# A change to a kernel

A Trainium2 kernel in raw Bass. Each change is traced through the code before it is run; then its result is given, and at the end why.

## The inputs

From the reference program:

~~~python
D_MODEL = 1024
BATCH = 1
SEQ = 512
DEPTH = 1
N_MIXERS = 4
QBLOCK = 128
NORM_EPS = 1e-6
NEG_BIG = -1e30
F32 = jnp.float32
DA_HEADS = 8
DA_HEAD_DIM = 64
DA_IN_WIDTH = 3 * DA_HEADS * 2 * DA_HEAD_DIM
NSA_HEADS = 16
NSA_KV_GROUPS = 2
NSA_HEAD_DIM = 64
NSA_QBLOCK = 64
CMP_BLOCK = 32
CMP_STRIDE = 16
CMP_HIDDEN = 256
SEL_BLOCK = 64
N_SELECT = 8
WINDOW = 512
NSA_IN_WIDTH = NSA_HEADS * NSA_HEAD_DIM + 6 * NSA_KV_GROUPS * NSA_HEAD_DIM + 3 * NSA_HEADS
GDN_HEADS = 8
GDN_HEAD_DIM = 128
GDN_CHUNK = 64
GDN_IN_WIDTH = 4 * GDN_HEADS * GDN_HEAD_DIM + 2 * GDN_HEADS
CONV_WIDTH = 4
LRU_WIDTH = D_MODEL
LRU_BLOCKS = 4
LRU_C = 8.0
N_GROUPS = 4
EXPERTS_PER_GROUP = 4
N_EXPERTS = N_GROUPS * EXPERTS_PER_GROUP
TOP_K_IN_GROUP = 2
D_EXPERT = 512
DEPTH_2 = 2
CHUNK = 64
HEAD_DIM = 64
ROPE_THETA = 10000.0
EPS = 1e-6
NEG = -1e30
A_HEADS = 8
IDX_HEADS = 4
IDX_DIM = 64
IDX_TOPK_MAX = 256
B_HEADS = 8
B_PAST_CHUNKS = 8
B_REL_CLIP = 256
C_HEADS = 8
D_HEADS = 8
D_KV_HEADS = 2
def setup_inputs(seed=0):
    out = dict(first_inputs(seed))
    for name, value in second_inputs(seed + 1).items():
        if name != "x":
            out[name + "_2"] = value
    return out
def setup_inputs(seed=0):
    import zlib
    import numpy as np
    out = dict(_drawn_inputs(seed))
    spreads = {}
    factors = {'da_q_norm': 3.175,
     'da_k_norm': 2.86,
     'da_lambda_k2': 5.115,
     'moe_b_group': 3.511,
     'moe_b_router': 16.874,
     'idx_k_ln_b_2': 45.192,
     'sinks_2': 37.552,
     'ffn_conv_b_2': 8.668,
     'norm_ffn': 3.338,
     'norm_mix_g_2': 3.858,
     'idx_k_ln_g_2': 8.0,
     'rel_bias_2': 4.61}
    for name, (base, spread) in spreads.items():
        noise = np.random.default_rng([zlib.crc32(name.encode()), seed]).standard_normal(out[name].shape)
        drawn = base * np.exp(spread * noise) if base else spread * noise
        out[name] = jnp.asarray(drawn.astype(out[name].dtype))
    for name, factor in factors.items():
        out[name] = (out[name] * factor).astype(out[name].dtype)
    return out
~~~

## The kernel

This version passes the check below. Parts that the changes do not touch are left out, as marked.

~~~python
from contextlib import ExitStack
import numpy as np
import concourse.bass as bass
from concourse import mybir
F32 = mybir.dt.float32
F32R = mybir.dt.float32r
I32 = mybir.dt.int32
U32 = mybir.dt.uint32
ALU = mybir.AluOpType
ACT = mybir.ActivationFunctionType
AX_X = mybir.AxisListType.X
P = 128
T = 512
D = 1024
DC = D // P
TT = T // P
# ... lines 17 to 97 left out
def emit_wait(eng, sem, value):
    if isinstance(value, int) and value <= 0:
        return
    eng.wait_ge(sem, value)
# ... lines 102 to 109 left out
class Stage(ExitStack):
# ... lines 111 to 113 left out
    def sem(self, name):
        s = self.nc.alloc_semaphore(f"{self.name}_{name}")
        self.sems.append(s)
        return s
    def dma_sem(self, name):
        return self.nc.alloc_semaphore(f"{self.name}_{name}")
    def __exit__(self, *exc):
        if exc[0] is None:
            nums = sorted(s.num for s in self.sems)
            first = 0
            for n in range(1, len(nums) + 1):
                if n == len(nums) or nums[n] != nums[n - 1] + 1:
                    self.nc.gpsimd.sem_clear(range(nums[first], nums[n - 1] + 1))
                    first = n
# ... lines 128 to 130 left out
class Chip:
    def __init__(self, nc, ctx, a):
        self.nc, self.ctx, self.a = nc, ctx, a
        def sb(name, shape, dt=F32):
# ... lines 135 to 144 left out
    def product(self, out, w, x, start, stop):
        (wh, wl), (xh, xl) = w, x
        mm = self.nc.tensor.matmul
        mm(out, wh, xh, start=start, stop=False)
        mm(out, wh, xl, start=False, stop=False)
        return mm(out, wl, xh, start=False, stop=stop)
# ... lines 151 to 153 left out
    def p(self, name, i=0, n=None):
        x, y = PARAMS[name]
        return self.param[:, x + i:(y if n is None else x + i + n)]
    def bank(self, i):
        return self.ps[:, i, :]
class Place:
    def __init__(self, nc, at, prefix=""):
        self.nc, self.at, self.prefix = nc, (at + 31) // 32 * 32, prefix
    def __call__(self, name, shape, dt=F32):
        n = 4
        for x in shape[1:]:
            n *= x
        t = self.nc.alloc_sbuf_tensor_at(self.prefix + name, shape, dt, offset=self.at)
        self.at += (n + 31) // 32 * 32
        return t
class Ring:
# ... lines 170 to 172 left out
        self.high = [place(f"{name}_wh{s}", [P, DC, P], F32R) for s in range(3)]
        self.low = [place(f"{name}_wl{s}", [P, DC, P], F32R) for s in range(3)]
        self.landed, self.rounded, self.split, self.used = (
            [st.sem(f"{n}{s}") for s in range(3)] for n in ("landed", "rounded", "split", "used"))
    def load(self, sp, i):
        s, n = i % 3, i // 3
        src = self.jobs[i]
        emit_wait(sp, self.split[s], n)
        sp.dma_start(self.slab[s][:, 0:src.shape[1], :], src).then_inc(self.landed[s], 16)
    def round(self, act, i):
        if i >= len(self.jobs):
            return
        s, n = i % 3, i // 3
        k = self.jobs[i].shape[1]
        act.wait_ge(self.landed[s], 16 * n + 16)
        emit_wait(act, self.used[s], n)
        self.c.nc.scalar.copy(self.high[s][:, 0:k, :], self.slab[s][:, 0:k, :]).then_inc(self.rounded[s], 1)
    def rest(self, pool, i):
        if i >= len(self.jobs):
            return
        s, n = i % 3, i // 3
        k = self.jobs[i].shape[1]
        pool.wait_ge(self.rounded[s], n + 1)
        self.c.nc.gpsimd.tensor_tensor(self.low[s][:, 0:k, :], self.slab[s][:, 0:k, :],
                                       self.high[s][:, 0:k, :].bitcast(F32), ALU.subtract).then_inc(self.split[s], 1)
# ... lines 198 to 206 left out
    def parts(self, pe, i):
        s = i % 3
        pe.wait_ge(self.split[s], i // 3 + 1)
        return self.high[s], self.low[s]
    def done(self, mm, i):
        mm.then_inc(self.used[i % 3], 1)
    def wait_used(self, eng, i):
        eng.wait_ge(self.used[i % 3], i // 3 + 1)
class Norms:
    def __init__(self, c, st, place):
        self.c = c
        self.rs, self.ssum, self.col = place("rs", [P, T]), place("ssum", [P, T]), place("rscol", [P, TT])
# ... lines 219 to 225 left out
    def low(self, dve, k, m, gain):
# ... lines 227 to 238 left out
    def high(self, act, k, m, gain):
# ... lines 240 to 242 left out
    def square(self, act, k, m, sqt):
        self.have(act, k, m)
        if m:
            emit_wait(act, self.summed, 7 * k + max(m - 2, 0))
        else:
            emit_wait(act, self.inverted, k)
# ... lines 249 to 260 left out
    def columns(self, pe, k):
        pe.wait_ge(self.inverted, k + 1)
        for tt in range(TT):
            mm = self.c.nc.tensor.matmul(self.c.ps[:, 7, 8 * tt:8 * tt + 1], self.rs[0:1, P * tt:P * tt + P],
                                         self.c.k("ones")[0:1, 0:1], start=True, stop=True)
        mm.then_inc(self.spread, 1)
    def keep_columns(self, dve, nth):
        dve.wait_ge(self.spread, nth + 1)
        self.c.nc.vector.tensor_copy(self.col[:, :], self.c.ps[:, 7, 0:8 * TT:8]).then_inc(self.col_ok, 1)
# ... lines 270 to 273 left out
ROPE, DIRECT = ("dsa", "sink"), ("rel", "forget")
FIRST = {"rel": 4, "dsa": 0, "forget": 0, "sink": 4}
class Pairs:
    def __init__(self, c, st, name, kinds, ring, j0, o0, norms, k, buf, biases, nth, select=None):
        self.c, self.kinds, self.ring, self.j0, self.o0, self.norms, self.k = c, kinds, ring, j0, o0, norms, k
# ... lines 279 to 299 stand in the diff
    def keys(kind, qt):
        return (128 * max(qt - 1, 0) if kind == "sink" else 0), 128 * (qt + 1)
# ... lines 302 to 323 left out
    def load_bias(self, sp, r):
# ... lines 325 to 327 left out
        emit_wait(sp, self.shifted, 8 * r)
# ... lines 329 to 336 left out
    def swap(self, sp, job):
        for r in range(4, 8):
            for i in self.parts(r)[:2]:
                if self.job(r, i) + 6 != job:
                    continue
                raw, swapped = self.buf["raw"], self.buf["swapped"]
                have, swap = ((self.q_raw, self.q_swap), (self.k_raw, self.k_swap))[i]
                sp.wait_ge(have, r - 3)
                emit_wait(sp, self.q_half2, r - 3 if i else r - 4)
                emit_wait(sp, self.k_half2, self.kv(r) - 4)
                for at in range(0, P, 32):
# ... lines 348 to 357 stand in the diff
    def gpsimd(self, pool):
        c, nc, ring, buf = self.c, self.c.nc, self.ring, self.buf
        def mask(r):
            kind, btile = self.kind(r), buf["btile"]
            if kind == "rel":
                pool.wait_ge(self.b_in, 16 * r + 16)
                for s in range(2):
                    d = btile[:, s, T - P:T]
                    nc.gpsimd.tensor_tensor(d, d, c.k("cmask"), ALU.add).then_inc(self.b_ok, 1)
            elif kind == "forget":
                pool.wait_ge(self.b_in, 64 * r + 64)
                for s in range(2):
                    for qt in range(TT):
                        d = btile[:, s, OFF[qt] + P * qt:OFF[qt] + P * qt + P]
                        nc.gpsimd.tensor_tensor(d, d, c.k("cband")[:, T - P:T], ALU.add).then_inc(self.b_ok, 1)
        def turn(r, i):
            swap, half2, ready = ((self.q_swap, self.q_half2, self.q_ok), (self.k_swap, self.k_half2, self.k_ok))[i]
            pool.wait_ge(swap, 64 * (r - 3))
            pool.wait_ge(ready, self.kv(r) if i else r)
# ... lines 377 to 390 stand in the diff
        o = (buf["o_high"], buf["o_low"])
        last = self.chunk(7)
        early = [i for i in range(DC) if i != last]
# ... lines 394 to 401 left out
        def turn(r, kind, g):
            for j in range(TT):
                if g:
                    pe.wait_ge(self.copied, 8 * (r - 1) + j + 1)
                for qt in range(j, min(TT, j + 2) if kind == "sink" else TT):
                    k0, _ = self.keys(kind, qt)
                    at = OFF[qt] + P * j - k0
# ... lines 409 to 415 stand in the diff
                    for g in range(2):
                        rows = slice(HD * g, HD * g + HD)
                        mm = nc.tensor.matmul(c.ps[rows, 7, P * j:T], v[:, j, rows], probT[:, g, j, P * j:T],
# ... lines 419 to 424 stand in the diff
                            rows = slice(HD * g, HD * g + HD)
                            mm = nc.tensor.matmul(c.ps[rows, 7, P * qt:P * qt + P], v[:, j, rows],
                                                  probT[:, g, j, P * qt:P * qt + P], start=(j == max(qt - 1, 0)),
                                                  stop=(j == qt))
            mm.then_inc(self.pv_done, 1)
# ... lines 430 to 439 stand in the diff
        for r in range(9):
# ... lines 441 to 449 stand in the diff
                if r == 1 and before_scores:
                    before_scores(pe)
                pe.wait_ge(self.q_ok, r)
                pe.wait_ge(self.k_ok, self.kv(r))
                scores(ka, ORDER if ka == "sink" else ORDER[:4])
            if go and r > 1:
                project(r, 0)
            if not go:
                pe.wait_ge(self.o_ok, 7)
# ... lines 459 to 464 left out
            if kv:
                project(r, 1)
            if not go:
                fill(1, early, True)
            if r == 0 and after_k:
                after_k(pe)
# ... lines 471 to 489 stand in the diff
        def finish(m, rest):
            pe.wait_ge(self.o_ok, 8)
            mm = ring.multiply(pe, self.o0 + m, c.bank(4 + m), o, [(j, j) for j in rest], False, True)
            ring.done(mm, self.o0 + m)
# ... lines 494 to 499 stand in the diff
        c, nc, ring, buf = self.c, self.c.nc, self.ring, self.buf
# ... lines 501 to 510 left out
        def copy_turned(r, kind, g):
            for j in range(TT):
                hi = min(T, P * (j + 2)) if kind == "sink" else T
                act.wait_ge(self.turned, 8 * (r - 1) + 4 * g + j + 1)
                nc.scalar.copy(probT[:, g, j, P * j:hi], c.ps[:, j, P * j:hi]).then_inc(self.copied, 1)
        def raw_out(r, i):
            ring.wait_used(act, self.job(r, i))
# ... lines 518 to 523 stand in the diff
            rope, kv = go and self.kind(r) in ROPE, go and not self.shared(r)
            if attend:
                exps(r, ka, ORDER if ka == "sink" else ORDER[:4])
            if rope:
# ... lines 528 to 533 stand in the diff
                ring.round(act, self.job(r, 0) + 3)
            if rope and kv:
# ... lines 536 to 538 left out
            if kv:
                ring.round(act, self.job(r, 1) + 3)
# ... lines 541 to 552 stand in the diff
    def vector(self, dve, after_q=None, after_k=None, last=None):
        c, nc, ring, buf, rs, col = self.c, self.c.nc, self.ring, self.buf, self.norms.rs, self.norms.col
        nmax, total, inv, esink, sink_u = (buf[n] for n in ("nmax", "total", "inv", "esink", "sink_u"))
        qT, kT, v, tmp, tmp2 = (buf[n] for n in ("qT", "kT", "v", "tmp", "tmp2"))
        def shift(r, kind, tiles, at):
            for t, (qt, s) in enumerate(tiles):
                i = COL[qt, s]
                dve.wait_ge(self.scored, 6 * (r - 1) + (6 if kind == "sink" else SCORED_AT[at + t]))
# ... lines 561 to 576 left out
        def direct(r, i):
            ring.wait_used(dve, self.job(r, i))
            emit_wait(dve, self.scored, 6 * r)
            dst = (qT, kT)[i]
            nc.vector.scalar_tensor_tensor(out=dst[:, :], in0=c.bank(4 + i), scalar=QK_SCALE if i == 0 else 1.0,
                                           in1=rs[:, :], op0=ALU.mult, op1=ALU.mult)\
              .then_inc((self.q_ok, self.k_ok)[i], 1)
        def rotated(r, i):
# ... lines 585 to 588 left out
            dve.wait_ge(self.rope_ok, 2)
            nc.vector.scalar_tensor_tensor(out=tmp[:, i, :], in0=c.bank(4 + i), scalar=QK_SCALE if i == 0 else 1.0,
                                           in1=buf["cosr"][:, :], op0=ALU.mult, op1=ALU.mult).then_inc(half, 1)
            dve.wait_ge(half, r - 3)
# ... lines 593 to 602 stand in the diff
                if ka == "dsa":
                    dve.wait_ge(self.select.marked, 6)
                if ka == "sink":
                    s0 = PARAMS["sinks"][0] + 2 * (r - 5)
                    pair = c.param[:, s0:s0 + 2]
                    nc.vector.tensor_copy(sink_u[:, :, 0], pair).then_inc(self.sink_ok, 1)
                    nc.vector.tensor_scalar(sink_u[:, :, 1], pair, -1.0, None, ALU.mult).then_inc(self.sink_ok, 1)
                    dve.wait_ge(self.sink_ok, 2 * (r - 4))
# ... lines 611 to 616 left out
                if go and not rope:
                    direct(r, 0)
                normalise(r, ka, ORDER[4:], 1)
            elif go and not rope:
                direct(r, 0)
# ... lines 622 to 628 stand in the diff
                self.select.top_keys(dve, r - 1, 0)
            if go and not rope:
# ... lines 631 to 633 left out
            if rope:
                rotated(r, 0)
                if kv:
# ... lines 637 to 647 stand in the diff
            if attend:
                dve.wait_ge(self.o_high, r)
                at = self.chunk(r - 1)
                nc.vector.tensor_tensor(buf["o_low"][:, at, :], c.bank(7), buf["o_high"][:, at, :].bitcast(F32),
                                        ALU.subtract).then_inc(self.o_ok, 1)
# ... lines 653 to 656 left out
class Back:
    def __init__(self, c, ring, j0, pieces, norms, k, gain, sqt, src, banks, done=None, base=0,
                 taps=None):
        self.c, self.ring, self.j0, self.pieces, self.norms, self.k = c, ring, j0, pieces, norms, k
        self.gain, self.sqt, self.src, self.banks, self.done, self.base = gain, sqt, src, banks, done, base
        self.taps = taps
    def job(self, m, a):
        return self.j0 + self.pieces * m + a
    def bank(self, m):
        return self.c.bank(self.banks[m % 3])
# ... lines 667 to 680 left out
    def vector(self, dve):
        for m in range(DC):
            self.ring.wait_used(dve, self.job(m, self.pieces - 1))
# ... lines 684 to 701 left out
class Up:
    def __init__(self, c, ring, layer, j0, norms, k, buf, sems):
        self.c, self.ring, self.layer, self.j0, self.norms, self.k, self.buf = c, ring, layer, j0, norms, k, buf
        self.evac, self.based, self.tap1, self.tap0, self.gated, self.multiplied, self.out_high, self.done = sems
        self.cw, self.cb = PARAMS["convw"][0] + layer * 2 * FC * 3, PARAMS["convb"][0] + layer * 2 * FC
    def weight(self, j, v, tap):
        at = self.cw + (j + v * FC) * 3 + tap
        return self.c.param[:, at:at + 1]
    def nth(self, j, v):
        return 2 * (FC * self.layer + j) + v
    def tensor(self, pe):
        c, ring = self.c, self.ring
# ... lines 714 to 730 left out
    def sum(self, j, v):
        return self.buf["acc"][:, 2 if v else j % 2, :]
    def scalar(self, act):
        c, nc, ring, hid = self.c, self.c.nc, self.ring, self.buf["hid_high"]
# ... lines 735 to 754 left out
    def vector(self, dve):
        c, nc, buf, ring, rs = self.c, self.c.nc, self.buf, self.ring, self.norms.rs
        dve.wait_ge(self.norms.inverted, self.k + 1)
        for j in range(FC):
# ... lines 759 to 775 left out
            dve.wait_ge(self.tap0, self.nth(j, 1) + 1)
            emit_wait(dve, self.done, jj - 1)
# ... lines 778 to 780 left out
            nc.vector.tensor_tensor(buf["hid_low"][:, j, :], c.bank(4 + j % 2), buf["hid_high"][:, j, :].bitcast(F32),
                                    ALU.subtract).then_inc(self.done, 1)
class Select:
    def __init__(self, c, st, ring, j0, norms, buf):
        self.c, self.ring, self.j0, self.norms, self.buf = c, ring, j0, norms, buf
        (self.w_in, self.w_high, self.w_ok, self.weighed) = (
            st.sem(f"sel_{n}") for n in ("w_in", "w_high", "w_ok", "weighed"))
    def begin(self, st, buf):
        self.buf.update(buf)
        (self.evac, self.meaned, self.step, self.sq, self.varred, self.rooted, self.rotated, self.ready, self.scored,
         self.reluded, self.accd, self.kready, self.logged, self.turned, self.taken, self.centred, self.wi_ok,
         self.half, self.scaled, self.marked) = (
             st.sem(f"sel_{n}") for n in (
# ... lines 794 to 798 left out
        c, ring, x, buf = self.c, self.ring, self.norms.x, self.buf
# ... lines 800 to 810 left out
    def tensor_weigh(self, pe):
        c, x, buf = self.c, self.norms.x, self.buf
        pe.wait_ge(self.w_ok, 1)
        for j in range(DC):
            mm = c.product(c.ps[0:4, 3, :], (buf["wwh"][:, j, :], buf["wwl"][:, j, :]),
                           (x[0][:, j, :], x[1][:, j, :]), j == 0, j == DC - 1)
# ... lines 817 to 823 stand in the diff
                                     c.k("ident")[0:4, 0:4])
        mm.then_inc(self.turned, 1)
        for m, i in enumerate((1, 2)):
            nc.tensor.matmul(c.bank(i), c.k("rot"), raw[:, i, :], start=True, stop=True).then_inc(self.rotated, 1)
        pe.wait_ge(self.norms.col_ok, 1)
# ... lines 829 to 839 left out
    def tensor_scores(self, pe):
        c, fin = self.c, self.buf["fin"]
        pe.wait_ge(self.ready, 3)
        pe.wait_ge(self.wi_ok, 1)
        for t, qt in enumerate((1, 2, 3)):
            for h in range(4):
# ... lines 846 to 848 left out
                c.nc.tensor.matmul(c.ps[:, h, 0:P * (qt + 1)], fin[hd, 1 + h // 2, P * qt:P * qt + P],
                                   fin[hd, 0, 0:P * (qt + 1)], start=True, stop=True).then_inc(self.scored, 1)
# ... lines 851 to 853 left out
        buf = self.buf
# ... lines 855 to 857 left out
        buf = self.buf
# ... lines 859 to 862 left out
        buf = self.buf
# ... lines 864 to 866 left out
        c, nc, buf = self.c, self.c.nc, self.buf
# ... lines 868 to 872 left out
        c, nc, buf = self.c, self.c.nc, self.buf
# ... lines 874 to 881 left out
        c, nc, buf, rs, ring = self.c, self.c.nc, self.buf, self.norms.rs, self.ring
# ... lines 883 to 885 left out
            nc.vector.tensor_tensor(buf["sraw"][:, i, :], c.bank(i), rs[:, :], ALU.mult).then_inc(self.evac, 1)
        dve.wait_ge(self.weighed, 1)
        nc.vector.tensor_tensor(buf["wiT"][0:4, :], c.ps[0:4, 3, :], rs[0:4, :], ALU.mult).then_inc(self.evac, 1)
    def vector_after_q(self, dve):
        c, nc, buf = self.c, self.c.nc, self.buf
        raw, tmp, fin, wi = (buf[n] for n in ("sraw", "stmp", "fin", "wi"))
# ... lines 892 to 903 left out
    def vector_after_k(self, dve):
        c, nc, buf = self.c, self.c.nc, self.buf
        raw, tmp, tmp2, fin = (buf[n] for n in ("sraw", "stmp", "stmp2", "fin"))
# ... lines 907 to 918 left out
    def vector_scores(self, dve):
        c, nc, buf = self.c, self.c.nc, self.buf
        wi, rel, selb = buf["wi"], buf["rel"], buf["selb"]
# ... lines 922 to 944 left out
        nc, buf = self.c.nc, self.buf
# ... lines 946 to 954 left out
        for _ in range(share):
# ... lines 956 to 962 left out
class Gate:
    def __init__(self, c, st, norms, buf):
        self.c, self.norms, self.buf = c, norms, buf
# ... lines 966 to 968 left out
    def load(self, sp):
        sp.dma_start(self.buf["wf"][:, :, :], self.c.a["w_forget"]).then_inc(self.w_in, 16)
# ... lines 971 to 975 left out
        buf = self.buf
# ... lines 977 to 979 left out
        buf = self.buf
# ... lines 981 to 984 left out
        c, buf, x = self.c, self.buf, self.norms.x
# ... lines 986 to 991 left out
    def scalar(self, act):
        c, nc, buf = self.c, self.c.nc, self.buf
        ab, e = buf["g_ab"], buf["g_e"]
# ... lines 995 to 1000 left out
    def vector(self, dve, k):
        c, nc, buf = self.c, self.c.nc, self.buf
        x, low, ab, one, cum = (buf[n] for n in ("g_x", "g_low", "g_ab", "g_one", "g_cum"))
# ... lines 1004 to 1021 left out
    def load(self, sp, g):
        sp.dma_start(self.c.h[:, 2 * g:2 * g + 2, :], self.c.a["xT"][:, 2 * g:2 * g + 2, :]).then_inc(self.landed[g], 16)
# ... lines 1024 to 1030 left out
        self.c, self.ring, self.norms, self.buf = c, ring, norms, buf
        self.o0 = 24
# ... lines 1033 to 1042 left out
    def job(self, r, i):
        return 3 * r + i
# ... lines 1045 to 1071 left out
        c, nc, ring, buf, x = self.c, self.c.nc, self.ring, self.buf, self.norms.x
# ... lines 1073 to 1095 left out
        def project(r, i, ready=None):
            mm = ring.multiply(pe, self.job(r, i), c.bank(4 + i), x, [(j, j) for j in range(DC)], True, True, ready)
            ring.done(mm, self.job(r, i))
# ... lines 1099 to 1108 left out
        def turn_v(r):
            pe.wait_ge(self.v_copied, r + 1)
            for j in range(TT):
                mm = nc.tensor.transpose(c.ps[:, 6, P * j:P * j + P], vT[:, P * j:P * j + P], c.k("ident"))
            mm.then_inc(self.v_turned, 1)
# ... lines 1114 to 1173 left out
        c, nc, ring, buf = self.c, self.c.nc, self.ring, self.buf
# ... lines 1175 to 1230 left out
        c, nc, buf = self.c, self.c.nc, self.buf
# ... lines 1232 to 1240 left out
        nc, buf = self.c.nc, self.buf
# ... lines 1242 to 1248 left out
        c, nc, ring, buf, rs, col = self.c, self.c.nc, self.ring, self.buf, self.norms.rs, self.norms.col
# ... lines 1250 to 1338 left out
        self.c, self.ring, self.norms, self.buf, self.experts = c, ring, norms, buf, experts
        self.j0 = 24
# ... lines 1341 to 1344 left out
    def bank(self, m):
        return self.c.bank(4 + m % 3)
    def store(self, sp):
        sp.wait_ge(self.rowed, 8)
        for tt in range(TT):
# ... lines 1350 to 1354 left out
        c, nc, ring, buf = self.c, self.c.nc, self.ring, self.buf
        xw, wr = buf["xw"], buf["wr"]
        def chunk(i, rows=True):
            pe.wait_ge(self.whole_ok, i + 1)
            nc.tensor.matmul(c.ps[0:20, 2, :], wr[:, i, :], xw[:, i, :], start=(i == 0), stop=(i == DC - 1))\
              .then_inc(self.logits, 1)
            if rows:
                turn(i)
# ... lines 1363 to 1378 left out
        chunk(7, rows=False)
        pe.wait_ge(self.norms.summed, 14)
        for tt in range(TT):
# ... lines 1382 to 1385 left out
        for tt in range(TT):
# ... lines 1387 to 1391 left out
        c, nc, ring, buf, norms = self.c, self.c.nc, self.ring, self.buf, self.norms
# ... lines 1393 to 1426 left out
        self.c, self.out, self.buf, self.listed = c, out, buf, listed
# ... lines 1428 to 1431 left out
    def load(self, sp):
        c, a, buf = self.c, self.c.a, self.buf
        sp.dma_start(buf["wr"][:, :, :], a["w_route"]).then_inc(self.out.w_in, 16)
        sp.dma_start(buf["rec"][:, :, :, :], a["rec"]).then_inc(self.rec_in, 16)
        sp.dma_start(c.slots[:, 24, :], a["empty"][0:P, :]).then_inc(self.rec_in, 16)
# ... lines 1437 to 1441 left out
        c, buf = self.c, self.buf
# ... lines 1443 to 1459 left out
        nc, buf = self.c.nc, self.buf
# ... lines 1461 to 1464 left out
        c, nc, buf = self.c, self.c.nc, self.buf
# ... lines 1466 to 1469 left out
        first = c.k("first")
# ... lines 1471 to 1522 left out
        for tt in range(TT):
# ... lines 1524 to 1547 left out
        c, nc, buf = self.c, self.c.nc, self.buf
# ... lines 1549 to 1551 left out
        for tt in range(TT):
            nc.vector.tensor_scalar(C[:, tt, :], c.k("iota"), dst[:, tt:tt + 1], None, ALU.is_equal)\
                .then_inc(self.found2, 1)
        for tt in range(TT):
# ... lines 1556 to 1559 left out
        c, nc, buf = self.c, self.c.nc, self.buf
# ... lines 1561 to 1575 left out
        self.c, self.buf, self.route, self.ring, self.ring_job = c, buf, route, ring, ring_job
# ... lines 1577 to 1591 left out
    def last(self, eng):
        return eng.value_load(self.c.tiles[0:1, 24:25], min_val=PAIRS // P - 1, max_val=MAX_TILES - 1)
    def nth(self, i, k, end=False):
# ... lines 1595 to 1597 left out
    def buffer(self, i, k, end=False):
        return (k if isinstance(i, int) and i == 0 else (k - 8 if end else k) + 2) % RING
    def parted(self, i, k, end=False):
# ... lines 1601 to 1605 left out
    def rest(self, dve, i, k, end=False):
        b = self.buffer(i, k, end)
        dve.wait_ge(self.rounded, self.nth(i, k, end) + 1)
        self.c.nc.vector.tensor_tensor(self.buf["wl"][b][:, :], self.piece(k), self.buf["wh"][b][:, :].bitcast(F32),
                                       ALU.subtract).then_inc(self.split, 1)
    def round(self, act, i, k, end=False):
        if k % 2 == 0:
            act.wait_ge(self.w_in[k // 2], 16 * i + (0 if k >= 8 else 16))
        emit_wait(act, self.used, self.nth(i, k, end) - RING + 1)
        self.c.nc.scalar.copy(self.buf["wh"][self.buffer(i, k, end)][:, :], self.piece(k)).then_inc(self.rounded, 1)
# ... lines 1616 to 1622 left out
    def load(self, sp, i, first, before, expert=None):
        a, slabs = self.c.a, self.slabs
        e = expert
        if e is None:
            e = sp.value_load(self.c.tiles[0:1, bass.ds(i, 1)], min_val=0, max_val=N_EXP - 1)
        x = first // 4
        src = a[("w_gate", "w_up", "w_down")[x]]
        for k in (first, first + 2):
            if before is not None:
                for j in (k, k + 1):
                    wait_apart(sp, *self.parted(before, j), self.passed_sp)
            n = slabs["gud"[x]].shape[1] // 2
            at = slice(n * (k - first) // 2, n * (k - first) // 2 + n)
            rows = src[e:e + 1, :, at] if isinstance(e, int) else src[bass.ds(e, 1), :, at]
            sp.dma_start(slabs["gud"[x]][:, at, :], rows.rearrange("a p k m -> (a p) k m")).then_inc(self.w_in[k // 2], 16)
# ... lines 1638 to 1647 left out
        repeat(sp, self.count(sp), body, peel=2)
# ... lines 1649 to 1654 left out
        for tt in range(TT):
# ... lines 1656 to 1662 left out
        c, nc, buf = self.c, self.c.nc, self.buf
# ... lines 1664 to 1707 left out
        c, nc, buf = self.c, self.c.nc, self.buf
        xT, hT, hh, xg, high, low = (buf[n] for n in ("xT", "hT", "hh", "xg", "wh", "wl"))
# ... lines 1710 to 1731 left out
        def down(i, at, end=False):
# ... lines 1733 to 1769 left out
        down(n, n, end=True)
        pe.wait_ge(self.hot, 2 * TT)
        for some in (range(5), range(5, DC)):
# ... lines 1773 to 1785 left out
                    mm = nc.tensor.matmul(c.ps[:, DEALT[m], P * tt:P * tt + P], buf["sum"][0][:, tt, P * m:P * m + P],
                                          c.k("ident"), start=False, stop=(tt == TT - 1))
# ... lines 1788 to 1792 left out
        c, nc, buf = self.c, self.c.nc, self.buf
# ... lines 1794 to 1851 left out
        c, nc, buf = self.c, self.c.nc, self.buf
# ... lines 1853 to 1900 left out
            nc.vector.tensor_tensor(buf["sum"][0][:, tt, :], buf["sum"][0][:, tt, :], buf["sum"][1][:, tt, :], ALU.add)\
# ... lines 1902 to 1911 left out
def first_half(c, ring, at, mem, after, select):
    nc, a = c.nc, c.a
    with Stage(nc, "one") as st:
        norms = FirstNorms(c, st, Place(nc, mem["norms"], "one_"))
        base = mem["free"]
        buf = {}
        p = Place(nc, base, "one_")
        for n, shape, dt in (("o_high", [P, DC, T], F32R), ("o_low", [P, DC, T], F32R), ("qT", [P, T], F32),
                             ("kT", [P, T], F32), ("vT", [P, T], F32), ("v", [P, TT, P], F32),
                             ("raw", [P, 2, T], F32), ("tmp", [P, 2, T], F32), ("prob", [P, 2, PW], F32),
                             ("probT", [P, TT, T], F32), ("btile", [P, 2, T], F32), ("oraw", [P, T], F32),
                             ("osq", [P, T], F32)):
# ... lines 1924 to 1927 left out
        high, low = [], []
# ... lines 1929 to 1981 left out
        with nc.Block("one") as block:
            @block.sync
            def _(sp):
# ... lines 1985 to 2012 left out
            def _(pool):
# ... lines 2014 to 2021 left out
            def _(pe):
# ... lines 2023 to 2029 left out
            def _(act):
# ... lines 2031 to 2057 left out
            def _(dve):
# ... lines 2059 to 2084 left out
def second_half(c, ring, at, mem, norms, select):
    nc, a = c.nc, c.a
    with Stage(nc, "two") as st:
        sem = st.sem
        wf, base = mem["wf"], mem["free"]
        ab = {}
        p = Place(nc, base)
        for n, shape, dt in (("o_high", [P, DC, T], F32R), ("o_low", [P, DC, T], F32R), ("qT", [P, T], F32),
# ... lines 2093 to 2096 left out
                             ("nmax", [P, 8], F32), ("total", [P, 8], F32), ("inv", [P, 8], F32),
                             ("esink", [P, 8], F32), ("sink_u", [P, 2, 2], F32), ("sqt", [P, 2, T], F32)):
# ... lines 2099 to 2107 stand in the diff
        for n in ("g_x", "g_ab", "g_e", "g_one", "g_cum", "g_low"):
            ab[n] = p(n, [8, T])
        ab.update(wf)
        fb = {}
        p = Place(nc, base)
# ... lines 2113 to 2118 left out
        scaled, out_sem = sem("scaled"), sem("out")
        up_sems = [sem(n) for n in ("evac", "based", "tap1", "tap0", "gated", "multiplied", "out_high", "done")]
        done, taps = up_sems[-1], up_sems[3]
# ... lines 2122 to 2126 left out
        att = [Pairs(c, st, "even", ("rel", "dsa"), ring, at["a0"], at["o0"], norms, 0, ab, rel_bias, 0,
                     select=select),
# ... lines 2129 to 2135 left out
        with nc.Block("two") as block:
            @block.sync
            def _(sp):
# ... lines 2139 to 2154 left out
            def _(pool):
# ... lines 2156 to 2165 left out
            def _(pe):
# ... lines 2167 to 2181 left out
            def _(act):
# ... lines 2183 to 2197 left out
            def _(dve):
# ... lines 2199 to 2215 left out
def build(nc, a):
    with ExitStack() as ctx:
# ... lines 2218 to 2223 left out
        keep.at = mem["x"] + 2 * 4 * DC * T
        def chunks(w, n):
# ... lines 2226 to 2231 stand in the diff
            return [w[j, :, v] for j in range(FC) for v in range(2)]
# ... lines 2233 to 2241 stand in the diff
            jobs += more
        with Stage(nc, "weights") as st:
            ring = Ring(c, st, keep, "ring", jobs)
            mem["free"] = keep.at
            norms = Norms(c, st, Place(nc, mem["norms"], "two_"))
            select = Select(c, st, ring, at["idx"], norms, mem["ww"])
# ... lines 2248 to 2250 left out
def pack(inputs):
# ... lines 2252 to 2254 left out
    def fm(w):
        k, m = w.shape
        return np.ascontiguousarray(w.reshape(k // P, P, m // P, P).transpose(2, 1, 0, 3))
    def mv(w):
        k, m = w.shape
# ... lines 2260 to 2265 stand in the diff
    def put(name, value):
        x, y = PARAMS[name]
# ... lines 2268 to 2286 left out
    we, wo = i["even_w_in_2"][0], i["odd_w_in_2"][0]
    ki = we[:, 1792:1856]
    ug = i["ffn_w_up_2"]
    out = {
        "xT": np.ascontiguousarray(i["x"][0].T.reshape(DC, P, T).transpose(1, 0, 2)),
        "params": par, "consts": consts, "alibi": alibi, "rec": rec, "empty": empty,
        "relE": np.ascontiguousarray(i["rel_bias_2"][0][:, np.clip(511 - np.arange(640), -256, 256) + 256]),
        "w_da": qkv(wd[:, 0:1024], wd[:, 1024:2048], wd[:, 2048:3072]),
        "w_da_out": fm(i["da_w_out"][0]),
        "w_route": mv(np.concatenate([i["moe_w_group"][0], i["moe_w_router"][0]], axis=1)),
# ... lines 2297 to 2308 stand in the diff
    }
    for layer in range(2):
        f = fm(ug[layer])
        out[f"w_ff_up{layer}"] = np.ascontiguousarray(np.stack([f[:FC], f[FC:]], axis=2))
# ... lines 2313 to 2331 left out
~~~

## The check

Each version is built for the chip and then run in the instruction-level simulator with its race detector on. The run must end, and the outputs must be finite and agree with the reference within bounds. A version can fail by a data race, a semaphore race, a deadlock, NaN or inf, wrong values, a read of memory that it has not written, or a refusal by the build. The simulator fills memory that was never written with NaN and refuses most reads of bytes that still belong to an earlier tile. The race detector takes semaphore waits and drains, with what follows from them, as order. Queue order serves between TensorE's matmuls and transposes, except in the row-tile case below; on another engine it does not order a compute instruction's write after an earlier compute instruction's read, whatever the distance. It also counts as data races, when nothing orders them, two engines on one PSUM bank and 32-partition quadrant, reads included; two matmuls from different row tiles of one tiling mode into one bank and quadrant; and two Pool instructions in which different Q7 cores both read or both write the same 16 partitions, the cores being counted from each operand's start partition. A wait on an engine's compute instruction covers its earlier compute instructions. Most reads of SBUF or PSUM bytes last written under another tensor's name are refused, padding included.

## Change 1, to the kernel above

~~~diff
--- before.py
+++ after.py
@@ -279,21 +279,27 @@
         self.buf, self.biases, self.nth, self.select = buf, biases, nth, select
         names = ("b_in", "b_ok", "q_raw", "k_raw", "q_swap", "k_swap", "q_half", "k_half", "q_half2", "k_half2",
                  "q_ok", "k_ok", "v_ok", "scored", "shifted", "expd", "inv_ok", "inv2_ok", "normed", "turned",
-                 "copied", "pv_done", "o_high", "o_ok", "sink_ok", "v_copied", "v_turned", "rope_ok")
+                 "copied", "pv_done", "o_high", "o_ok", "sink_ok", "v_copied", "v_turned", "rope_ok", "v_all", "v_out")
         (self.b_in, self.b_ok, self.q_raw, self.k_raw, self.q_swap, self.k_swap, self.q_half, self.k_half,
          self.q_half2, self.k_half2, self.q_ok, self.k_ok, self.v_ok, self.scored, self.shifted, self.expd,
          self.inv_ok, self.inv2_ok, self.normed, self.turned, self.copied, self.pv_done, self.o_high, self.o_ok,
-         self.sink_ok, self.v_copied, self.v_turned, self.rope_ok) = (st.sem(f"{name}_{n}") for n in names)
+         self.sink_ok, self.v_copied, self.v_turned, self.rope_ok, self.v_all, self.v_out) = (st.sem(f"{name}_{n}") for n in names)
+        self.v_of = buf["v_of"]
     def kind(self, r):
         return self.kinds[r // 4]
     def shared(self, r):
         return r < 8 and self.kind(r) == "sink" and r % 4 > 0
     def parts(self, r):
-        return (0,) if self.shared(r) else (0, 1, 2)
+        if r < 8 and self.kind(r) == "sink":
+            return (0,) if self.shared(r) else (0, 1, 2)
+        return (0, 1) if r < 8 else (0, 1, 2)
+    def vjobs(self, g):
+        return self.j0 + (0 if self.select and g == 0 else 6 if self.select else 2)
     def kv(self, r):
         return sum(not self.shared(n) for n in range(r))
     def job(self, r, i):
-        return self.j0 + sum(len(self.parts(n)) for n in range(r)) + i
+        early = 4 if self.select else 0
+        return self.j0 + early + (4 if r else 0) + sum(len(self.parts(n)) for n in range(r)) + i
     def chunk(self, r):
         return FIRST[self.kind(r)] + r % 4
     @staticmethod
@@ -348,10 +354,12 @@
                     to = at + 32 if at % 64 == 0 else at - 32
                     sp.dma_start(swapped[to:to + 32, :], raw[at:at + 32, i, :]).then_inc(swap, 16)
     def sync(self, sp, before_bias=None):
+        at = self.j0 + 3
         for r in range(1, 9):
-            for i in self.parts(r):
-                self.swap(sp, self.job(r, i))
-                self.ring.load(sp, self.job(r, i))
+            while at <= self.job(r, self.parts(r)[-1]):
+                self.swap(sp, at)
+                self.ring.load(sp, at)
+                at += 1
             if r == 1 and before_bias:
                 before_bias(sp)
             self.load_bias(sp, r - 1)
@@ -377,14 +385,20 @@
             pool.wait_ge(self.rope_ok, 2)
             nc.gpsimd.tensor_tensor(buf["tmp2"][:, i, :], buf["swapped"][:, :], buf["sinr"][:, :], ALU.mult)\
               .then_inc(half2, 1)
+        def rest_v(g):
+            for n in range(4):
+                ring.rest(pool, self.vjobs(g) + n + 3)
+        if self.select:
+            rest_v(0)
         for r in range(8):
             rope = self.kind(r) in ROPE
             for i in self.parts(r):
-                if i == 2:
-                    mask(r)
                 ring.rest(pool, self.job(r, i) + 3)
                 if rope and i < 2:
                     turn(r, i)
+            if r == 0:
+                rest_v(1)
+            mask(r)
     def tensor(self, pe, after_q=None, after_k=None, after_v=None, turned_v=None, before_scores=None):
         c, nc, ring, buf, x = self.c, self.c.nc, self.ring, self.buf, self.norms.x
         qT, kT, vT, v, raw, prob, probT = (buf[n] for n in ("qT", "kT", "vT", "v", "raw", "prob", "probT"))
@@ -409,7 +423,11 @@
                     mm = nc.tensor.transpose(c.ps[:, j, P * qt:P * qt + P], prob[:, g, at:at + P], c.k("ident"))
                 mm.then_inc(self.turned, 1)
         def values(r, kind):
-            pe.wait_ge(self.v_ok, self.kv(r))
+            if kind == "sink":
+                pe.wait_ge(self.v_ok, 1)
+            else:
+                pe.wait_ge(self.v_all, 8 if kind == "dsa" else 4)
+                v = self.v_of[self.chunk(r - 1)]
             if kind != "sink":
                 for j in range(TT):
                     pe.wait_ge(self.copied, 8 * (r - 1) + 4 + j + 1)
@@ -419,6 +437,7 @@
                                               start=(j == 0), stop=(j == TT - 1))
             else:
                 pe.wait_ge(self.copied, 8 * r)
+                v = buf["v"]
                 for qt in range(TT):
                     for j in range(max(qt - 1, 0), qt + 1):
                         for g in range(2):
@@ -430,10 +449,26 @@
         def project(r, i, ready=None):
             mm = ring.multiply(pe, self.job(r, i), c.bank(4 + i), x, [(j, j) for j in range(DC)], True, True, ready)
             ring.done(mm, self.job(r, i))
+        def project_v(g):
+            for n in range(4):
+                high, low = ring.parts(pe, self.vjobs(g) + n)
+                w = [t.rearrange("p (a b) m -> p a (b m)", a=2) for t in (high, low)]
+                for tt in range(TT):
+                    if n == 0 and g and tt > 1:
+                        pe.wait_ge((self.q_ok, self.k_ok)[tt - 2], 1)
+                    if n == 0 and g and tt == 1 and self.select:
+                        pe.wait_ge(self.select.wi_ok, 1)
+                    for a in range(2):
+                        mm = c.product(c.bank(self.v_banks(g)[tt]),
+                                       [h[:, 2 * n + a, P * tt:P * tt + P] for h in x], [t[:, a, :] for t in w],
+                                       n == 0 and a == 0, n == 3 and a == 1)
+                    if n == 3 and tt < TT - 1:
+                        mm.then_inc(self.v_out, 1)
+                ring.done(mm, self.vjobs(g) + n)
         def fill(m, some, start):
             ring.multiply(pe, self.o0 + m, c.bank(4 + m), o, [(j, j) for j in some], start, False)
-        def turn_v(r):
-            pe.wait_ge(self.v_copied, r + 1)
+        def turn_v():
+            pe.wait_ge(self.v_copied, 1)
             for j in range(TT):
                 mm = nc.tensor.transpose(c.ps[:, 6, P * j:P * j + P], vT[:, P * j:P * j + P], c.k("ident"))
             mm.then_inc(self.v_turned, 1)
@@ -441,9 +476,15 @@
             attend, go = r > 0, r < 8
             ka = self.kind(r - 1) if attend else None
             kv = go and not self.shared(r)
+            if r == 0 and self.select:
+                self.norms.columns(pe, self.k)
+                pe.wait_ge(self.norms.col_ok, self.nth + 1)
+                project_v(0)
+            if r == 0:
+                emit_wait(pe, self.v_all, 4 if self.select else 0)
             if go and r <= 1:
                 emit_wait(pe, self.q_ok, r)
-                project(r, 0, None if r else self.x_ready)
+                project(r, 0, None if r or self.select else self.x_ready)
                 if r == 0 and after_q:
                     after_q(pe)
             if attend:
@@ -471,19 +512,20 @@
             if attend:
                 pe.wait_ge(self.normed, 8 * r)
                 turn(r, ka, 0)
-            if kv:
-                emit_wait(pe, self.v_ok, r)
+            if r == 0:
+                project_v(1)
+                if after_v:
+                    after_v(pe)
+            if go and 2 in self.parts(r):
                 project(r, 2)
-                if r == 0 and after_v:
-                    after_v(pe)
-            if not go:
-                pe.wait_ge(self.v_ok, self.kv(8))
             if attend:
                 turn(r, ka, 1)
                 values(r, ka)
-            if kv:
-                turn_v(r)
-                if r == 0 and turned_v:
+            if go and 2 in self.parts(r):
+                turn_v()
+            if r == 0:
+                pe.wait_ge(self.v_all, 8 if self.select else 4)
+                if turned_v:
                     turned_v(pe)
         half = len(early) // 2 + 1
         fill(2, early[:half], True)
@@ -494,6 +536,8 @@
         finish(0, [last])
         finish(1, [last])
         finish(2, early[half:] + [last])
+    def v_banks(self, g):
+        return (6, 3, 4, 5) if g else (4, 5, 6, 7)
     def x_ready(self, pe, j):
         pe.wait_ge(self.norms.xlow, 8 * self.k + j + 1)
     def scalar(self, act, first=None, middle=None, last=None):
@@ -518,6 +562,9 @@
             emit_wait(act, (self.q_ok, self.k_ok)[i], r)
             nc.scalar.activation(raw[:, i, :], c.bank(4 + i), ACT.Copy, scale=QK_SCALE if i == 0 else 1.0)\
               .then_inc((self.q_raw, self.k_raw)[i], 1)
+        def round_v(g):
+            for n in range(4):
+                ring.round(act, self.vjobs(g) + n + 3)
         for r in range(9):
             attend, go = r > 0, r < 8
             ka = self.kind(r - 1) if attend else None
@@ -528,6 +575,8 @@
                 raw_out(r, 0)
             if attend and ka != "sink":
                 exps(r, ka, ORDER[4:])
+            if r == 0 and self.select:
+                round_v(0)
             if r == 0 and first:
                 first(act)
             if go:
@@ -541,12 +590,14 @@
             if attend:
                 copy_turned(r, ka, 0)
                 copy_turned(r, ka, 1)
-            if kv:
+            if r == 0:
+                round_v(1)
+                if last:
+                    last(act)
+            if go and 2 in self.parts(r):
                 ring.wait_used(act, self.job(r, 2))
                 nc.scalar.copy(vT[:, :], c.bank(6)).then_inc(self.v_copied, 1)
                 ring.round(act, self.job(r, 2) + 3)
-                if r == 0 and last:
-                    last(act)
             if attend:
                 act.wait_ge(self.pv_done, r)
                 nc.scalar.copy(buf["o_high"][:, self.chunk(r - 1), :], c.bank(7)).then_inc(self.o_high, 1)
@@ -593,10 +644,25 @@
             dve.wait_ge(half2, r - 3)
             emit_wait(dve, self.scored, 6 * r)
             nc.vector.tensor_tensor(dst[:, :], tmp[:, i, :], tmp2[:, i, :], ALU.add).then_inc(ok, 1)
+        def values_out(g):
+            dve.wait_ge(self.norms.col_ok, self.nth + 1)
+            kind = self.kinds[1] if self.select and g else self.kinds[0]
+            first = FIRST[kind]
+            for tt in range(TT):
+                if tt < TT - 1:
+                    dve.wait_ge(self.v_out, 3 * (g if self.select else 0) + tt + 1)
+                else:
+                    ring.wait_used(dve, self.vjobs(g) + 3)
+                nc.vector.tensor_scalar(buf["v_all"][:, first:first + 4, P * tt:P * tt + P],
+                                        c.bank(self.v_banks(g)[tt]).rearrange("p (j e) -> p j e", j=4),
+                                        col[:, tt:tt + 1], None, ALU.mult).then_inc(self.v_all, 1)
         for r in range(9):
             attend, go = r > 0, r < 8
             ka = self.kind(r - 1) if attend else None
             rope, kv = go and self.kind(r) in ROPE, go and not self.shared(r)
+            if r == 0 and self.select:
+                self.norms.keep_columns(dve, self.nth)
+                values_out(0)
             if attend:
                 if ka in DIRECT:
                     dve.wait_ge(self.b_ok, (2 if ka == "rel" else 8) * r)
@@ -622,7 +688,8 @@
             if r == 0:
                 for n, t in (("cos", "cosr"), ("sin", "sinr")):
                     nc.vector.tensor_tensor(buf[t][:, :], c.k(n), rs[:, :], ALU.mult).then_inc(self.rope_ok, 1)
-                self.norms.keep_columns(dve, self.nth)
+                if not self.select:
+                    self.norms.keep_columns(dve, self.nth)
                 if after_q:
                     after_q(dve)
             if self.select and 0 < r < 5:
@@ -637,11 +704,10 @@
                     rotated(r, 1)
             if self.select and 0 < r < 5:
                 self.select.top_keys(dve, r - 1, 1)
-            if kv:
-                dve.wait_ge(self.v_turned, r + 1)
-                emit_wait(dve, self.pv_done, r)
-                if r == 0:
-                    dve.wait_ge(self.norms.col_ok, self.nth + 1)
+            if r == 0:
+                values_out(1)
+            if go and 2 in self.parts(r):
+                dve.wait_ge(self.v_turned, 1)
                 nc.vector.tensor_tensor(v[:, :, :], c.bank(6).rearrange("p (a e) -> p a e", a=TT),
                                         col[:, :].unsqueeze(2).broadcast_to([P, TT, P]), ALU.mult)\
                   .then_inc(self.v_ok, 1)
@@ -817,7 +883,6 @@
         mm.then_inc(self.weighed, 1)
     def tensor_after_q(self, pe):
         c, nc, raw = self.c, self.c.nc, self.buf["sraw"]
-        self.norms.columns(pe, 0)
         pe.wait_ge(self.evac, 4)
         for tt in range(TT):
             mm = nc.tensor.transpose(c.ps[:, 3, 8 * tt:8 * tt + 4], self.buf["wiT"][0:4, P * tt:P * tt + P],
@@ -2099,9 +2164,13 @@
             ab[n] = p(n, shape, dt)
         top = p.at
         p = Place(nc, base)
-        for n, shape, dt in (("sraw", [P, 3, T], F32), ("stmp", [P, 3, T], F32), ("stmp2", [P, T], F32),
-                             ("fin", [P, 3, T], F32), ("wiT", [4, T], F32), ("wi", [P, TT, 4], F32)):
+        for n, shape, dt in (("sraw", [P, 3, T], F32), ("stmp", [P, 3, T], F32), ("stmp2", [P, T], F32)):
             ab[n] = p(n, shape, dt)
+        p = Place(nc, base + 40960)
+        for n, shape, dt in (("fin", [P, 3, T], F32), ("wiT", [4, T], F32), ("wi", [P, TT, 4], F32)):
+            ab[n] = p(n, shape, dt)
+        ab["v_all"] = Place(nc, base + 16384)("v_all", [P, DC, T])
+        ab["v_of"] = [Place(nc, base + 16384 + 4 * T * m)(f"v_of{m}", [P, TT, P]) for m in range(DC)]
         p = Place(nc, base + 32768 + 8192 + 12288 + 10240)
         ab["rel"] = p("rel", [P, 2, 4, T])
         p = Place(nc, base)
@@ -2226,6 +2295,8 @@
             return [w[m] for m in range(n)]
         def heads(w, n=4):
             return [w[r, i] for r in range(n) for i in range(3)]
+        def some(w, first, end):
+            return [w[r, i] for r in range(first, end) for i in range(2)]
         def thirds(w):
             return [w[m, :, lo:hi] for m in range(DC) for lo, hi in ((0, 8), (8, 15), (15, 22))]
         def pairs(w):
@@ -2233,9 +2304,11 @@
         jobs, at = [], {}
         for name, more in (("da", heads(a["w_da"], 8)), ("o", chunks(a["w_da_out"], DC)),
                            ("idx", [a["w_idx"][i] for i in (2, 0, 1)]),
-                           ("a0", heads(a["w_rel"]) + heads(a["w_dsa"])), ("o0", chunks(a["w_even_out"], DC)),
+                           ("a0", chunks(a["w_rel_v"], 4) + some(a["w_rel"], 0, 1) + chunks(a["w_dsa_v"], 4)
+                            + some(a["w_rel"], 1, 4) + some(a["w_dsa"], 0, 4)), ("o0", chunks(a["w_even_out"], DC)),
                            ("u0", pairs(a["w_ff_up0"])), ("d0", thirds(a["w_ff_down0"])),
-                           ("a1", heads(a["w_fgt"]) + [a["w_snk"][i] for i in (0, 4, 5, 1, 2, 3)]),
+                           ("a1", some(a["w_fgt"], 0, 1) + chunks(a["w_fgt_v"], 4) + some(a["w_fgt"], 1, 4)
+                            + [a["w_snk"][i] for i in (0, 4, 5, 1, 2, 3)]),
                            ("o1", chunks(a["w_odd_out"], DC)), ("u1", pairs(a["w_ff_up1"])),
                            ("d1", thirds(a["w_ff_down1"]))):
             at[name] = len(jobs)
@@ -2260,6 +2333,10 @@
         return np.ascontiguousarray(w.reshape(k // P, P, m).transpose(1, 0, 2))
     def qkv(q, k, v):
         return np.ascontiguousarray(np.stack([fm(q), fm(k), fm(v)], axis=1))
+    def qk(q, k):
+        return np.ascontiguousarray(np.stack([fm(q), fm(k)], axis=1))
+    def byk(w):
+        return np.ascontiguousarray(mv(w).reshape(P, 4, 2 * w.shape[1]).transpose(1, 0, 2).reshape(4, P, DC, P))
     def by_group(w):
         return w.reshape(-1, 2, 4, HD).transpose(0, 2, 1, 3).reshape(-1, 8 * HD)
     par = np.zeros((P, N_PARAM), np.float32)
@@ -2297,12 +2374,12 @@
         "w_gate": np.ascontiguousarray(i["moe_w_gate"][0].reshape(N_EXP, DC, P, D_EXP).transpose(0, 2, 1, 3)),
         "w_up": np.ascontiguousarray(i["moe_w_up"][0].reshape(N_EXP, DC, P, D_EXP).transpose(0, 2, 1, 3)),
         "w_down": np.ascontiguousarray(i["moe_w_down"][0].reshape(N_EXP, 4, P, D).transpose(0, 2, 1, 3)),
-        "w_dsa": qkv(we[:, 0:512], we[:, 512:1024], we[:, 1024:1536]),
+        "w_dsa": qk(we[:, 0:512], we[:, 512:1024]), "w_dsa_v": byk(we[:, 1024:1536]),
         "w_idx": fm(np.concatenate([we[:, 1536:1792], ki, ki], axis=1)),
         "w_idxw": mv(we[:, 1856:1860]),
-        "w_rel": qkv(we[:, 1860:2372], we[:, 2372:2884], we[:, 2884:3396]),
+        "w_rel": qk(we[:, 1860:2372], we[:, 2372:2884]), "w_rel_v": byk(we[:, 2884:3396]),
         "w_even_out": fm(i["even_w_out_2"][0]),
-        "w_fgt": qkv(wo[:, 0:512], wo[:, 512:1024], wo[:, 1024:1536]),
+        "w_fgt": qk(wo[:, 0:512], wo[:, 512:1024]), "w_fgt_v": byk(wo[:, 1024:1536]),
         "w_forget": mv(wo[:, 1536:1544]),
         "w_snk": fm(np.concatenate([by_group(wo[:, 1544:2056]), wo[:, 2056:2312]], axis=1)),
         "w_odd_out": fm(np.concatenate([i["odd_w_out_2"][0][:512], by_group(i["odd_w_out_2"][0][512:].T).T])),
~~~

### Trace

1. The hunks in order:
   - `Pairs.__init__` adds semaphores `v_all` and `v_out` and takes `buf["v_of"]`. `parts`, `job` and the new `vjobs` renumber the weight jobs.
   - `sync` loads in job order.
   - `gpsimd` adds `rest_v` and calls `mask` after the parts.
   - PE `values` reads `v_of[chunk]` for the kinds other than sink. `project_v` projects four heads' values directly, in banks 4,5,6,7 or 6,3,4,5.
   - In the PE loop, `columns` and `project_v(0)` come first for the even layer. `project_v(1)` follows k at r = 0. `project(r, 2)` and `turn_v` remain only for the unshared sink round.
   - ACT gets `round_v`. The vT copy remains only for sink.
   - DVE gets `values_out`, which writes `v_all`, and keeps the columns early.
   - `tensor_after_q` loses `columns`.
   - `second_half` moves `fin`, `wiT`, `wi` to base + 40960. `v_all` goes to base + 16384, and eight `v_of` tensors go over it.
   - `build` and `pack` get new job lists and the layouts `qk` and `byk`.

2. Job numbers, even layer.
   - The list is 4 rel v, 2 rel q/k, 4 dsa v, 6 rel, 8 dsa, which is 24 jobs.
   - `vjobs(0)` = j0, `job(0,0)` = j0+4, `vjobs(1)` = j0+6, `job(1,0)` = j0+4+4+2 = j0+10, `job(7,1)` = j0+4+4+14+1 = j0+23. All match the list.
   - Odd layer: 2 + 4 + 6 + 6 = 18. `vjobs(1)` = j0+2, `job(1,0)` = j0+6, `job(4,0)` = j0+12, `job(7,0)` = j0+17. These match too.

3. Ring order.
   - Even ACT rounds j0+3..6, then 7 and 8, then 9..12, then 13. Pool's rests run in the same order.
   - `sync` starts at j0+3. At r = 1 it loads up to j0+11, and at r = 8 up to `job(8,2)` = j0+26, equal to Pool's last rest (`job(7,1)` + 3).
   - Does moving `mask(0)` behind `rest(12)` close a cycle? Load 12 stands in `sync` iteration r = 2, before `load_bias(1)`, whose wait is `shifted` ≥ 8. `load_bias(0)` waits for 0.
   - A middle trip: `mask(1)` stands behind `rest(14)`. Load 14 is in iteration 3, before `load_bias(2)` waits for 16. No cycle.

4. Do the rope swaps still come in time with two jobs a round?
   - `job(4,0)` + 6 = j0+22 falls in iteration 7, and `job(7,1)` + 6 = j0+29 = o0+5.
   - In the odd layer `job(7,0)` + 6 = j0+23 is also o0+5, with o0 = j0+18, and those numbers did not change. The loads past `job(8,2)` are in left-out lines, but they already had to cover o0+5.
   - Whether `load_bias(5)` waits in a dsa round depends on left-out lines 325 to 327. Nothing printed shows a bias for dsa: `mask` has only rel and forget branches. No finding is taken from it.

5. Value layout.
   - `byk` puts input chunks 2n and 2n+1 in slab n, each 512 columns wide. `"p (a b) m -> p a (b m)"` with a=2 gives [128, 2, 512].
   - The stationary operand is `h[:, 2n+a, P*tt:P*tt+P]` and the moving one is 512 wide, so one bank receives tokens × 4 heads.
   - `start` is true only at n = 0, a = 0, and `stop` only at n = 3, a = 1. One accumulation group is open per bank, so no group's clearing hits another.
   - DVE takes PSUM in fp32 with a [P,1] scalar and writes SBUF, which is legal.

6. PSUM handovers.
   - In the even layer `columns` writes bank 7, and PE waits `col_ok` before `project_v(0)` reuses the bank. It waits `v_all` ≥ 4 before q goes into bank 4.
   - In `project_v(1)`, bank 3 waits `wi_ok`, bank 4 waits `q_ok` ≥ 1 and bank 5 waits `k_ok` ≥ 1.
   - `v_out` reaches 3 after g = 0 and 6 after g = 1. The waits are 1..3 and 4..6. In the odd layer they are 1..3. The fourth bank uses `wait_used`.
   - `after_v` runs before the `v_all` ≥ 8 wait. What the callers pass is left out, so whether it writes bank 3 cannot be said.

7. Removed waits.
   - `emit_wait(pe, self.v_ok, r)` guarded bank 6. Its new reader `values_out(1)` is covered by PE's `v_all` wait at the end of r = 0.
   - The sink v is written once, so `v_ok` ≥ 1, `v_copied` ≥ 1 and `v_turned` ≥ 1 suffice, and no earlier `pv_done` is owed.
   - In `values`, v becomes a local name. Both branches assign it before use.

8. SBUF placement.
   - `o_high` takes base..+16384 and `o_low` +16384..+32768. `v_all` is 8·512·4 = 16384 bytes, exactly over `o_low`.
   - Is a head's value overwritten before use? `o_low[:, chunk(r-1), :]` is written by DVE after `o_high` ≥ r, which ACT gives after `pv_done` ≥ r. PE has by then read that chunk's values, and the other chunks are untouched. Closed.
   - `sraw`, `stmp`, `stmp2` end at +14336, clear of `v_all`. `fin`, `wiT`, `wi` take 6144 + 2048 + 64 bytes from +40960, ending at +49216, before `rel` at +63488. The even layer writes `raw` and `tmp` only from r = 4.

9. Who writes what PE reads in `values`?
   - The read is `v[:, j, rows]` with `v = self.v_of[self.chunk(r - 1)]`. Each `v_of{m}` is its own allocation: `Place(nc, base + 16384 + 4 * T * m)(f"v_of{m}", [P, TT, P])`.
   - The only writer shown is `values_out`, with `nc.vector.tensor_scalar(buf["v_all"][:, first:first + 4, P * tt:P * tt + P], ...)`. It writes under the tensor name `v_all`.
   - At r = 1 in the even layer kind = rel, chunk(0) = 4, and the read is `v_of4`: bytes base+24576..+26624. That is chunk 4 of `v_all`, so the numbers are right, but the name is another.
   - Might something write under `v_of4`? No printed line writes any `v_of`. These are separate allocations at a fixed offset, unlike the `bitcast` uses, which stay on one tensor.
   - The check refuses most reads of bytes last written under another tensor's name. The first PV matmul after `v_all` ≥ 4 and `copied` meets that refusal on every schedule.

10. Weighing. The name mismatch is certain, and it is reached in the first attended head of the even layer. Job order, semaphore counts, layout and overlay order all close. A bank 3 conflict through `after_v` is only possible and rests on unseen lines. The forecast is a refused read: `v_of4` over bytes that belong to `v_all`.

Verdict before the run: it reads memory that it has not written, or goes out of bounds (chance of passing: 8 in 100).

### Result

The version read memory that it had not written, or went out of bounds.

~~~text
RuntimeError: Attempt to read data for sbuf tensor v_of4_4601 (id: 166) accessed memory that's potentially conflicting with
  - v_all_4596 (line 166, 
~~~

## Trying a fix

Step 9 found this: the refused read of `v_of4_4601` is `values` at r = 1, chunk 4, and `v_all_4596` is the name `values_out` wrote under. The message is cut after `(line 166,`. Reading through `v_all` supplies one name for both sides and makes all eight `v_of` tensors unnecessary.

~~~diff
--- before.py
+++ after.py
@@ -285,5 +285,4 @@
          self.inv_ok, self.inv2_ok, self.normed, self.turned, self.copied, self.pv_done, self.o_high, self.o_ok,
          self.sink_ok, self.v_copied, self.v_turned, self.rope_ok, self.v_all, self.v_out) = (st.sem(f"{name}_{n}") for n in names)
-        self.v_of = buf["v_of"]
     def kind(self, r):
         return self.kinds[r // 4]
@@ -428,5 +427,5 @@
             else:
                 pe.wait_ge(self.v_all, 8 if kind == "dsa" else 4)
-                v = self.v_of[self.chunk(r - 1)]
+                v = buf["v_all"][:, self.chunk(r - 1), :].rearrange("p (j e) -> p j e", j=TT)
             if kind != "sink":
                 for j in range(TT):
@@ -2171,5 +2170,4 @@
             ab[n] = p(n, shape, dt)
         ab["v_all"] = Place(nc, base + 16384)("v_all", [P, DC, T])
-        ab["v_of"] = [Place(nc, base + 16384 + 4 * T * m)(f"v_of{m}", [P, TT, P]) for m in range(DC)]
         p = Place(nc, base + 32768 + 8192 + 12288 + 10240)
         ab["rel"] = p("rel", [P, 2, 4, T])
~~~

The view splits the 512 columns of one chunk into 4 by 128, so the same bytes are read, now under their writer's name. Each `o_low` chunk is written only after `pv_done`, so the other chunks keep the name `v_all`. No count or space grows. The risk is a fault hidden until now: `after_v` beside bank 3, or the later swaps around `load_bias(5)`, both resting on left-out lines. A pass is more likely than not. Chance of passing: 68 in 100.

The patched version passed the check.

The pass confirms that the read under `v_all` is accepted and that no second fault stopped the run (the patched version was not run on a chip). The program moves the same bytes in the same order, so the patch quiets the check. It gives up only the `v_of` list. Writing through the `v_of` names in `values_out` should also satisfy the check, with more instructions and with the `v_all` counts kept right; that version was not run. The forecast's two risks were guesses at left-out lines, and neither came true.

## Why change 1 failed

The deciding rule is the one stated under "The check": most reads of bytes last written under another tensor's name are refused, the PV matmul's read of `v_of4` among them. Before the change the DVE wrote `v[:, :, :]` and PE read the same tensor, `buf["v"]`, so one name served both sides. By the code's addresses and the `v_all` wait, a chip would read the right values from the failing version; only the checker objects (chip: not run).

The trace in hindsight. The forecast before the first run was right. Step 9 decided it. The message names no round, but it names the tensor that the first attended rel round reads.

Step 5 is false in "one bank receives tokens × 4 heads", as is step 1 in "four heads' values". The 512 columns are four chunks of 128, each holding two heads of 64 (`rows = slice(HD * g, HD * g + HD)` for g in 0, 1), so 8 heads. The fault does not depend on it.

Step 4's bias doubt and step 6's `after_v` bank 3 doubt rested on left-out lines. The patched version changes only how the values are named and read, so neither stops the simulator run; that settles nothing about a chip.

To carry over. When a change lays new tensors over any bytes of an existing one, check for every read that the bytes were last written under the tensor name being read. Equal addresses and a correct semaphore wait do not satisfy this check; a view of the written tensor does.
